# A change to a kernel

A Trainium2 kernel in raw Bass. Each change is traced through the code before it is run; then its result is given, and at the end why.

## The inputs

From the reference program:

~~~python
D_MODEL = 2048
BATCH = 1
SEQ = 256
DEPTH = 1
DEC_BATCH = 8
DEC_SEQ = 4
PAST_LEN = 2048
PAGE_SIZE = 128
D_MIX = D_MODEL
D_RG = D_MIX // 2
D_SC = D_MIX - D_RG
RG_HEADS = 16
RG_HEAD_DIM = D_RG // RG_HEADS
RG_CONV_W = 4
RG_C = 8.0
SC_GROUPS = 16
SC_CONV_W = 3
D_IN = 2 * D_RG + 3 * D_SC
N_MEM = 256
XA_HEADS = 4
XA_HEAD_DIM = D_MODEL // XA_HEADS
N_GROUPS = 4
EXPERTS_PER_GROUP = 4
N_EXPERTS = N_GROUPS * EXPERTS_PER_GROUP
TOP_K = 2
D_FF = D_MODEL // 4
EPS = 1e-6
kernel_name = "hymba_rglru_shortconv_memxattn_hmoe_step"
~~~

The reference program's inputs, by name, type and shape:

~~~text
x_prompt: float32 [1, 256, 2048]
x_sample: float32 [8, 4, 2048]
state_rglru_h: float32 [1, 8, 1024]
state_rglru_conv: float32 [1, 8, 3, 1024]
state_sconv: float32 [1, 8, 2, 1024]
cache_mem_k: float32 [1, 8, 256, 4, 512]
cache_mem_v: float32 [1, 8, 256, 4, 512]
mem_prompt: float32 [1, 256, 2048]
norm_mix: float32 [1, 2048]
w_in: float32 [1, 2048, 5120]
rg_conv_w: float32 [1, 4, 1024]
rg_conv_b: float32 [1, 1024]
rg_w_a: float32 [1, 16, 64, 64]
rg_b_a: float32 [1, 1024]
rg_w_x: float32 [1, 16, 64, 64]
rg_b_x: float32 [1, 1024]
rg_lambda: float32 [1, 1024]
sc_conv_w: float32 [1, 3, 1024]
norm_rg_out: float32 [1, 1024]
norm_sc_out: float32 [1, 1024]
w_out: float32 [1, 2048, 2048]
norm_xattn: float32 [1, 2048]
norm_mem: float32 [1, 2048]
xa_w_q: float32 [1, 2048, 2048]
xa_w_k: float32 [1, 2048, 2048]
xa_w_v: float32 [1, 2048, 2048]
xa_w_o: float32 [1, 2048, 2048]
norm_moe: float32 [1, 2048]
router_group_w: float32 [1, 2048, 4]
router_group_b: float32 [1, 4]
router_expert_w: float32 [1, 2048, 16]
router_expert_b: float32 [1, 16]
expert_w_gate: float32 [1, 16, 2048, 512]
expert_w_up: float32 [1, 16, 2048, 512]
expert_w_down: float32 [1, 16, 512, 2048]
norm_final: float32 [2048]
~~~

## The kernel

This version passes the check below. Parts that the changes do not touch are left out, as marked.

~~~python
import math
from contextlib import ExitStack
import numpy as np
import concourse.bass as bass
from concourse import mybir
ALU = mybir.AluOpType
ACT = mybir.ActivationFunctionType
AX = mybir.AxisListType
F32 = mybir.dt.float32
I32 = mybir.dt.int32
P = 128
D = 2048
DB = D // P
TP = 256
NB, ST = 8, 4
# ... lines 16 to 20 left out
NH = 4
HB = DB // NH
NG, EG = 4, 4
NE = NG * EG
TOP_K = 2
FF = D // 4
EPS = 1e-6
RG_C = 8.0
SCALE = 1.0 / math.sqrt(D // NH)
XP = TP + NB * (CW - 1 + ST) + CW - 1
XO = XP - (CW - 1)
UP = TP + NB * (SW - 1 + ST) + SW - 1
UO = UP - (SW - 1)
SLOTS = 8
TW = 512
KT = 4
RAW = 4
TH = T // 2
C = 64
NJ = 2 * -(-((TOP_K * T + NE * (C - 1)) // C) // 2)
NOWHERE = 1000
ROWS, _r = {}, 0
for _n, _c in (("norm_mix", 2), ("norm_xattn", 2), ("norm_mem", 2), ("norm_moe", 2), ("rg_conv_w", CW),
               ("rg_conv_b", 1), ("rg_b_a", 1), ("rg_b_x", 1), ("rg_lambda", 1), ("sc_conv_w", SW),
               ("norm_rg_out", 1), ("norm_sc_out", 1), ("state_rglru_conv", NB * (CW - 1)),
               ("state_rglru_h", NB), ("state_sconv", NB * (SW - 1)), ("norm_final", 2)):
    ROWS[_n] = _r
    _r += _c
NROWS = _r
S_CONV, S_H, S_SC = 0, (1 + NB) * (CW - 1), (1 + NB) * CW
NSTATE = S_SC + (1 + NB) * (SW - 1)
PE_EVENTS, MOE_SLOTS, REUSE = 11, 15, 12
HC = C // 2
# ... lines 54 to 60 stand in the diff
    TILE[_n] = _t
    _t += _c
UNIT, _u = {}, 0
for _n, _c in (("x", 1), ("pack", 1), ("h", 3), ("x_rest", 2), ("w_in", 8), ("mem", 2), ("gates", 2),
               ("w_mid", 4), ("gates_b", 2), ("w_last", 8),
               ("w_k", 3), ("mix_stat", 1), ("states", 1), ("w_k_last", 1), ("w_out", 8), ("w_q", 8),
               ("values", 8), ("heads", 2), ("w_o", 8), ("router", 1), ("logits", 1),
               ("places", 1), ("final_stat", 1), ("y", 3)):
    UNIT[_n] = _u
    _u += _c
# ... lines 71 to 77 stand in the diff
for _n, _c in (("w_in", 4), ("w_mid", 2), ("w_last", 4), ("w_out", 4), ("w_q", 4), ("w_o", 4)):
    GROUP[_n] = _g
    _g += _c
SUMS, _s = {}, 0
for _n, _c in (("w_in", 16), ("w_mid", 8), ("w_last", 16), ("w_k", 16), ("w_out", 16), ("w_q", 16), ("w_v", 16), ("w_o", 16)):
    SUMS[_n] = _s
    _s += _c
HREADY = {"w_in": 0, "w_mid": 0, "w_last": 0, "w_out": 1, "w_q": 2, "w_o": 3, "moe": 4, "final": 5}
CACHE_SLOTS = 7
KEYS = [[2, 3]] + [[4 + 4 * s, 7 + 4 * s] for s in range(NB - 1)]
VALUES = [[5 + 4 * s, 6 + 4 * s] for s in range(NB - 1)] + [[4 * NB, 4 * NB + 1]]
PROMPT_KEYS, PROMPT_VALUES = [0, 1], 4 * NB + 2
class Count:
    def __init__(self, sem):
        self.sem, self.n, self.i, self.per = sem, 0, None, 0
    def tick(self, ins, by=1):
        ins.then_inc(self.sem, by)
        self.n += by
        return ins
    def value(self, n=None):
        n = self.n if n is None else n
        return n if self.i is None else n + self.i * self.per
    def enter(self, i, per):
        self.i, self.per, self.start = i, per, self.n
    def leave_dynamic(self, times):
        assert self.n - self.start == self.per, (self.n - self.start, self.per)
        self.n, self.i = self.start, times
    def leave(self, times):
        assert self.n - self.start == self.per, (self.n - self.start, self.per)
        self.n = self.start + times * self.per
        self.i = None
def build(nc, a, o):
    ctx = ExitStack()
    with ctx:
# ... lines 112 to 122 left out
        mT = sb("mT", [P, DB, NM])
# ... lines 124 to 128 left out
        ones = sb("ones", [P, P])
# ... lines 130 to 135 left out
        rbias = sb("rbias", [P, NG + NE])
# ... lines 137 to 183 left out
        lg, at = cut(0, 3, NG + NE)
        gt, at = cut(at, 3, 20 * 4)
        same_logit, at = cut(at, NG + NE)
        gate16, at = cut(at, 3, NE)
        mask16, at = cut(at, 3, NE)
        posm, at = cut(at, 3, NE)
        w4, at = cut(at, 4)
        tab, at = cut(at, 6, NE)
        cmp, at = cut(at, NX, NE)
# ... lines 193 to 206 left out
        xe, at = cut(at, DB, 2 * C)
        y_pair, at = cut(at, D)
        pick, at = cut(at, 3, 2 * C)
# ... lines 210 to 212 left out
        before, at = cut(at, P)
        before_rep, at = cut(at, P)
        place_iota, at = cut(at, 2, C)
        token_no, at = cut(at, 4)
        actT, at = cut(at, 2, KT, C)
# ... lines 218 to 229 left out
        slot_token = tiles[0:1, SLOTS * KT * TW:SLOTS * KT * TW + 4 * C].bitcast(I32)
# ... lines 231 to 242 left out
        unit_done = sem("unit_done")
# ... lines 244 to 254 left out
        dve_step, pool_step = sem("dve_step"), sem("pool_step")
# ... lines 256 to 272 left out
        pick_ready, silu_ready = sem("pick_ready"), sem("silu_ready")
# ... lines 274 to 294 left out
        def read_out(eng, u, i=None, per=0):
            eng.wait_ge(half_free[u % 2], plus(2 * (u // 2) + 2, i, per))
        def after_event(eng, e, i=None, per=0):
            eng.wait_ge(unit_done, plus(e + 1, i, per))
        def after_tile(eng, t, i=None, per=0):
            eng.wait_ge(tile_used, plus(t + 1, i, per))
        def bank(u, b):
            return ps[:, 4 * (u % 2) + b, :]
# ... lines 303 to 316 left out
        def quarter_blocks(t):
            w = tile_of(t).rearrange("p (kp kk) (mp mm n) -> p kk mm kp mp n", kk=2, mp=2, mm=2)
            return [[w[:, kk, mm] for kk in range(2)] for mm in range(2)]
# ... lines 320 to 362 left out
        slot_sums = ps[0:1, 6, 3 * P:3 * P + 2 * C]
        place_sums = lambda c: bank(UNIT["places"], 1 + c // 2)[:, c % 2 * P:c % 2 * P + NE]
        first_slot_sums = bank(UNIT["places"], 2)[0:1, P:P + 2 * C]
        first_slot_roots = ps[0:C, 1, 0:2]
        slot_roots = ps[0:C, 6, T + 4:T + 6]
# ... lines 368 to 378 left out
        def slot_row(p, first, n):
            return slot_token[0:1, bass.ds(p % 2 * (2 * C) + first, n)]
# ... lines 381 to 387 left out
        def _(sp):
# ... lines 389 to 486 left out
            sp.dma_start(wr[:, :, NG:NG + NE], a["router_expert_w"][0].rearrange("(b p) g -> p b g", p=P)).then_inc(wr_loaded, 16)
# ... lines 488 to 492 left out
            def moe_load(m, src, i=None):
                if m >= MOE_SLOTS:
                    sp.wait_ge(tile_used, plus(TILE["moe"] + m - moe_lag(m) + 1, i, 24))
                elif m >= 14:
                    sp.wait_ge(tile_used, TILE["moe"])
# ... lines 498 to 505 left out
                else:
                    sp.wait_ge(tile_used, TILE["moe"] - RAW + 1 + (0, 1, 1, 2, 2, 3, 3)[m - 5])
# ... lines 508 to 518 left out
            def expert(g):
                return sp.value_load(expert_of[0:1, bass.ds(g, 1)], min_val=0, max_val=NE - 1)
            n_loops = sp.value_load(loops[0:1, 0:1], min_val=NE // 2 - 1, max_val=NJ // 2 - 1)
# ... lines 522 to 530 left out
            for c in range(3):
                read_out(sp, UNIT["y"] + c)
# ... lines 533 to 539 left out
        def _(pool):
# ... lines 541 to 546 left out
            nc.gpsimd.memset(ones[:, :], 1.0).then_inc(consts_set, 1)
# ... lines 548 to 551 left out
            nc.gpsimd.affine_select(out=seq_select[:, :], in_=ones[:, 0:NH * NB], compare_op=ALU.is_gt, fill=0.0, base=1,
# ... lines 553 to 604 left out
            nc.gpsimd.affine_select(out=before[:, :], in_=ones[:, :], compare_op=ALU.is_gt, fill=0.0, base=0,
                                    pattern=[[1, P]], channel_multiplier=-1).then_inc(consts_set, 1)
            nc.gpsimd.iota(place_iota[:, :, :], pattern=[[0, 2], [1, C]], base=0, channel_multiplier=0,
# ... lines 608 to 610 left out
            nc.gpsimd.tensor_copy(before_rep[0:NB * ST, :].rearrange("p (r t) -> p r t", r=4),
                                  before[0:NB * ST, 0:NB * ST].unsqueeze(1).broadcast_to([NB * ST, 4, NB * ST])
# ... lines 613 to 617 left out
            def gather(p, s, slots):
                for first in range(0, slots, 16):
                    at = C * s + first
# ... lines 621 to 628 left out
            n_loops = pool.value_load(loops[0:1, 0:1], min_val=NE // 2 - 1, max_val=NJ // 2 - 1)
            with pool.Fori(0, n_loops) as i:
                pool.wait_ge(slots_out, plus(2, i, 1))
                after_tile(pool, TILE["moe"] + 7, i, 24)
                gather(i + 1, 0, C)
                after_tile(pool, TILE["moe"] + 15, i, 24)
                gather(i + 1, 1, C)
        @block.tensor
        def _(pe):
            mm = nc.tensor.matmul
            def turn(u, src_of, rows, blocks=DB):
                start_unit(pe, u)
                for b in range(blocks):
                    t = nc.tensor.transpose(bank(u, b // 4)[:, b % 4 * P:b % 4 * P + rows], src_of(b),
                                            ident[0:rows, 0:rows])
                t.then_inc(unit_done, 1)
# ... lines 645 to 649 left out
            def turn_scaled(u, src, scale, rows):
                start_unit(pe, u)
                for b in range(DB):
                    m = mm(bank(u, b // 4)[:, b % 4 * P:b % 4 * P + rows], src[:, b * P:(b + 1) * P], scale,
                           start=True, stop=True)
                m.then_inc(unit_done, 1)
# ... lines 656 to 664 left out
            def stat(name, parts, squares, partial, i=None, per=0, groups=True):
                u = UNIT[name]
                start_unit(pe, u, i, per)
                for b, (w, sq, blocks, n) in enumerate(parts):
                    for k in blocks:
# ... lines 670 to 674 left out
                        m = mm(bank(u, b)[c:c + 32, 0:n], w[:, :], sq[:, k, :], start=(k < blocks[0] + 4),
                               stop=(k > blocks[-1] - 4))
                m.then_inc(unit_done, 1)
                pe.wait_ge(partial_ready, partial[1])
                for b, (w, sq, blocks, n) in enumerate(parts):
                    m = mm(bank(u, 2 + b)[:, 0:n], ones[:, :], rstd[:, partial[2] + b, 0:n], start=True, stop=True)
                m.then_inc(unit_done, 1)
            def project_tile(name, j, h, sums, i=None):
# ... lines 683 to 690 left out
                for mp in range(2):
                    if g == 0:
                        start_unit(pe, u + mp, i, 4)
                    def product(x, w, rhs, kp, first):
                        return mm(one(u + mp, x, TH), w[:, kp, mp, :], rhs, start=(first and g == 0 and kp == 0),
# ... lines 696 to 716 left out
            def gates(h):
                for n in range(2):
                    u = gates_unit(h, n)
                    start_unit(pe, u)
                    for b in range(HG):
                        m = mm(bank(u, b)[:, 0:XO], wbd[:, n, HG * h + b, :], xc[:, HG * h + b, :], start=True, stop=True)
                    m.then_inc(unit_done, 1)
# ... lines 724 to 734 left out
            def project_memory(name, j, parts):
# ... lines 736 to 740 left out
                def product(x, own, w, kp, first):
                    return mm(one(u, x, TW // 2), own, w[:, kp, :], start=(first and g == 0 and kp == 0),
# ... lines 743 to 772 left out
            for b in range(GB):
                t = nc.tensor.transpose(bank(u, b // 4)[0:NSTATE, b % 4 * P:b % 4 * P + P], states[:, b, :], ident[:, :])
            t.then_inc(unit_done, 1)
# ... lines 776 to 779 left out
            for j in range(16):
                project_tile("w_q", j, h_res, h_sums_q)
                if j == 3:
                    for k in range(DB):
# ... lines 784 to 786 left out
                        m = mm(spare_bank(0)[c:c + 32, :], mean_d[:, :], sq_res[:, k, :], start=(k < 4), stop=(k >= DB - 4))
                    m.then_inc(unit_done, 1)
                if j == 4:
                    pe.wait_ge(partial_ready, 2)
                    mm(spare_bank(1), ones[:, :], rstd[:, 0, :], start=True, stop=True).then_inc(unit_done, 1)
# ... lines 792 to 803 left out
            def score_prompt(c):
                for h in range(NH):
                    for k in range(HB):
                        m = mm(prompt_scores(c)[:, h // 2, h % 2 * NM:(h % 2 + 1) * NM],
                               qT[:, HB * h + k, c * P:(c + 1) * P], kT[:, HB * h + k, :], start=(k == 0), stop=(k == HB - 1))
                m.then_inc(scored, 1)
            def score_sequence(s):
                wait_turns(pe, 8 * (s + 2))
                pe.wait_ge(scores_out, 2 + s)
                for k in range(HB):
                    for h in range(NH):
                        m = mm(attention_bank(2)[32 * h:32 * h + 32, 0:NM], qT[:, HB * h + k, TP:T], kT[:, HB * h + k, :],
# ... lines 816 to 823 left out
            def weigh(s):
# ... lines 825 to 829 left out
                for c in range(2):
                    for h in range(NH):
                        m = mm(attention_bank(3)[32 * h:32 * h + 32, :], pT[:, c, 32 * h:32 * h + 32],
# ... lines 833 to 842 left out
            def head(h):
# ... lines 844 to 850 left out
                for b in range(HB):
                    for mc in range(2):
                        own = (cache_tile(PROMPT_VALUES)[:, TW * (2 * mc + h) + b * P:TW * (2 * mc + h) + (b + 1) * P] if h < 2
                               else kv_stage[:, h % 2, mc, b * P:(b + 1) * P])
                        m = mm(heads_banks(h)[:, b, :], own, pT_prompt[:, mc, TP * h:TP * (h + 1)],
# ... lines 856 to 865 left out
            for mp in range(2):
                read_out(pe, group_unit("w_q", 3, mp))
# ... lines 868 to 917 left out
            def route(g):
                pe.wait_ge(h_ready, 4 * HREADY["moe"] + g + 1)
                for k in range(4 * g, 4 * g + 4):
                    c = 32 * (k % 4)
                    mm(bank(u, 0)[c:c + 32, 0:T], wr[:, k, :], hT[:, k, :], start=(k < 4), stop=(k >= DB - 4))
                pe.wait_ge(squares_ready, 5 + g + 1)
                for k in range(4 * g, 4 * g + 4):
                    c = 32 * (k % 4)
                    m = mm(bank(u, 1)[c:c + 32, 0:T], mean_d[:, :], sq_res[:, k, :], start=(k < 4), stop=(k >= DB - 4))
                return m
            own_rows = (P, P, NB * ST)
            start_unit(pe, u)
            for g in range(4):
                m = route(g)
            m.then_inc(unit_done, 1)
            def keep_running(b, times):
                for n in range(times):
                    wait_moe_tile(pe, n // KT)
                    mm(ps[:, b, :], ident[:, :], moe_tile(n // KT)[:, n % KT * TW:(n % KT + 1) * TW], start=True, stop=True)
            def pick_rows(n):
                if n >= 3:
                    pe.wait_ge(rows_moved, n - 2)
                for b in range(2):
                    for old in range(KT):
                        m = mm(ps[P // KT * old:P // KT * (old + 1), ROWS_BANK[n] + b, 0:T], row_select[:, 2 * (n % 2) + b, :],
                               hT[:, KT * (n // 2) + old, :], start=True, stop=True)
                m.then_inc(rows_picked, 1)
            u = UNIT["logits"]
            start_unit(pe, u)
            pe.wait_ge(consts_set, 12)
            pick_rows(0)
            pe.wait_ge(logits_in, 1)
            pe.wait_ge(stat_out, 1)
            for c in range(3):
                own = rstd[:, 0, c * P:(c + 1) * P] if c < 2 else rstd[:, 1, 0:P]
                mm(bank(u, 2)[:, 32 * c:32 * c + NG + NE], own, same_logit[:, :], start=True, stop=True)
                m = mm(bank(u, 2)[:, 32 * c + 20:32 * c + 21], stat_sum[:, c * P:(c + 1) * P], ones[:, 0:1], start=True, stop=True)
# ... lines 955 to 962 stand in the diff
            pe.wait_ge(consts_set, 12)
            pe.wait_ge(mask_ready, 1)
            for c in range(3):
                for k in range(c + 1):
                    n = own_rows[k]
# ... lines 968 to 977 stand in the diff
                    m = mm(out, token_no[0:n, c:c + 1], pick[0:n, c, :], start=(c == 0), stop=(c == 2))
                m.then_inc(unit_done, 1)
            def take_roots(out):
                for s in range(2):
                    for c in range(3):
                        n = own_rows[c]
                        m = mm(out[:, s:s + 1], pick[0:n, c, C * s:C * s + C], h_rstd[0:n, c:c + 1], start=(c == 0), stop=(c == 2))
                return m
# ... lines 986 to 991 stand in the diff
                for g in groups:
                    wait_moe_tile(pe, t + 2 * g, i)
                    wait_moe_tile(pe, t + 2 * g + 1, i)
                    for k in range(KT):
                        b = KT * g + k
                        for n in range(2):
                            m = mm(ps[C * n:C * n + C, BRANCH_BANK + s, :], xe[:, b, C * s:C * s + C],
                                   moe_tile(t + 2 * g + n).rearrange("p (k n) -> p k n", k=KT)[:, k, :],
                                   start=(b == 0), stop=(b == DB - 1))
                    m.then_inc(tile_used, 2)
            def place():
                for c in range(3):
                    n = own_rows[c]
                    mm(ps[:, PLACE_BANK, T:T + 2], pick[0:n, c, :], job_gate[0:n, c, :], start=(c == 0), stop=(c == 2))
                for c in range(3):
                    n = own_rows[c]
                    nc.tensor.transpose(ps[:, PLACE_BANK, c * P:c * P + n], pick[0:n, c, :], ident[0:n, 0:n])
            def turn_act():
                for k in range(KT):
                    m = mm(ps[:, ACT_BANK, k * C:(k + 1) * C], act_nat[0:C, k * P:(k + 1) * P], ident[0:C, 0:C],
                           start=True, stop=True)
                m.then_inc(unit_done, 1)
            def scatter(u, i):
                if u < 2:
                    pe.wait_ge((y_low_out, y_high_out)[u], plus(1, i, 1))
                    pe.wait_ge(place_out, plus(1, i, 1))
                else:
                    pe.wait_ge(residual_added, plus(8 + u - 1, i, 8))
                for n in range(2):
                    j = 2 * u + n
                    m = mm(ps[:, 2 * (u % 2) + n, 0:T], y_pair[:, j * P:(j + 1) * P], spread[:, :], start=True, stop=True)
                m.then_inc(unit_done, 1)
            def second_branch(t, n, i, scattered):
# ... lines 1025 to 1029 left out
                if scattered:
                    scatter(4, i)
                branch(1, t, i, range(1, 2))
                if scattered:
                    scatter(5, i)
                branch(1, t, i, range(2, 4))
                pe.wait_ge(pick_ready, plus(n // 2 + 1, i, 1))
                take_roots(slot_roots)
                number_slots(slot_sums)
                if scattered:
                    scatter(6, i)
# ... lines 1041 to 1043 left out
                if scattered:
                    scatter(7, i)
            def down(i, last=False):
                pe.wait_ge(act_out, plus(2, i, 2))
                for k in range(KT):
                    for s in range(2):
                        wait_moe_tile(pe, 16 + 2 * k + s, i)
                    for b in range(4):
                        if k == 0 and b % 2 == 0:
                            pe.wait_ge(residual_added, plus(8 - 1 + b // 2, i, 8))
                        for s in range(2):
                            m = mm(ps[C * s:C * s + C, b, :], actT[:, s, k, :],
# ... lines 1056 to 1060 left out
            keep_running(3, WARM)
            take_roots(first_slot_roots).then_inc(unit_done, 1)
# ... lines 1063 to 1068 left out
            n_loops = pe.value_load(loops[0:1, 0:1], min_val=NE // 2 - 1, max_val=NJ // 2 - 1)
            read_out(pe, UNIT["places"])
            second_branch(8, 2, None, False)
            with pe.Fori(0, n_loops) as i:
                down(i)
                pe.wait_ge(xe_ready, plus(3, i, 2))
                for g in range(4):
                    branch(0, 24, i, range(g, g + 1))
                    scatter(g, i)
# ... lines 1078 to 1081 left out
            for q in range(4):
# ... lines 1083 to 1089 left out
                for b in range(4):
                    j = 4 * q + b
                    m = mm(ps[:, 4 * ((q + 1) % 2) + b, 0:T], y_pair[:, j * P:(j + 1) * P], spread[:, :], start=True, stop=True)
                m.then_inc(unit_done, 1)
            pe.wait_ge(last_added, 3)
            u = UNIT["final_stat"]
            own_tokens = (P, P, NB * ST)
            def turn_final(c, blocks):
                rows = own_tokens[c]
                for b in blocks:
                    m = nc.tensor.transpose(bank(UNIT["y"] + c, b // 4)[0:rows, b % 4 * P:(b % 4 + 1) * P],
                                            hT[:, b, c * P:c * P + rows], ident[:, :])
                return m
            def sum_squares(g):
                pe.wait_ge(squares_ready, 9 + g + 1)
                for k in range(4 * g, 4 * g + 4):
                    c = 32 * (k % 4)
                    m = mm(bank(u, 0)[c:c + 32, 0:T], mean_d[:, :], sq_final[:, k, :], start=(k < 4), stop=(k >= DB - 4))
# ... lines 1108 to 1115 left out
            m.then_inc(unit_done, 1)
            pe.wait_ge(h_ready, 4 * HREADY["final"] + 4)
            pe.wait_ge(last_gained, 4)
            turn_final(0, range(12, DB)).then_inc(unit_done, 1)
            turn_final(1, range(4, DB))
            pe.wait_ge(final_sum_out, 1)
            for c in range(3):
                m = mm(bank(u, 0)[0:own_tokens[c], 384 + c:385 + c], stat_sum[:, c * P:c * P + own_tokens[c]], ones[:, 0:1],
                       start=True, stop=True)
            m.then_inc(unit_done, 1)
            pe.wait_ge(final_root, 1)
            turn_final(1, range(4)).then_inc(unit_done, 1)
            read_out(pe, UNIT["y"])
            turn_final(2, range(DB)).then_inc(unit_done, 1)
        @block.scalar
        def _(act):
# ... lines 1132 to 1141 left out
            def scaled_out(name, u, dst, rows):
                for b in range(GB):
                    r = ROWS[name] + 1
                    m = fn(dst[:, GB + b, 0:rows], bank(u, 2 + b // 4)[:, b % 4 * P:b % 4 * P + rows], ACT.Copy,
                           scale=vec[:, b, r:r + 1])
                m.then_inc(half_free[u % 2], 1)
            read_out(act, UNIT["pack"])
# ... lines 1149 to 1163 left out
            def to_padded(dst, name, g, lead):
                for mp in range(2):
# ... lines 1166 to 1169 left out
                    for b in range(2):
                        m = copy(sample_cols(own[:, b, lead + TP:], lead, ST),
                                 bank(u, b)[:, TP:T].rearrange("p (b t) -> p b t", t=ST))
# ... lines 1173 to 1179 left out
            def gates(h):
                for n, (dst, bias) in enumerate(((gr, "rg_b_a"), (gi, "rg_b_x"))):
                    u = gates_unit(h, n)
                    after_event(act, EVENT["gates"] + 2 * h + n)
                    for b in range(HG):
                        c = ROWS[bias]
                        m = fn(dst[:, b, :], bank(u, b)[:, 0:XO], ACT.Sigmoid, bias=vec[:, HG * h + b, c:c + 1])
# ... lines 1187 to 1209 left out
            def store_memory(n, g):
# ... lines 1211 to 1216 left out
                read_out(act, u)
# ... lines 1218 to 1229 left out
            read_out(act, u)
# ... lines 1231 to 1242 left out
            def squares(first, dst):
                for g in range(4):
                    for mp in range(2):
                        read_out(act, first + 2 * g + mp)
# ... lines 1247 to 1258 left out
                act.wait_ge(max_ready, 1 + c)
                for h in range(NH):
                    n = NH * c + h
                    m = fn(pr_prompt[:, n, :], prompt_scores(c)[:, h // 2, h % 2 * NM:(h % 2 + 1) * NM], ACT.Exp,
                           bias=st_prompt[:, 1, n:n + 1], scale=SCALE, accum_out=st_prompt[:, 2, n:n + 1])
                m.then_inc(scores_out, 1)
            keys_out(8, range(8))
            act.wait_ge(states_stored, 16 * 6)
            for s in range(NB):
                act.wait_ge(max_ready, 3 + s)
                fn(pr[:, :], attention_bank(2)[:, 0:NM], ACT.Exp, bias=st[:, 1:2], scale=SCALE,
                   accum_out=st[:, 2:3]).then_inc(scores_out, 1)
                if s < NB - 1:
                    keys_out(8 * (s + 2), range(6))
                    if s == NB - 2:
                        keys_out(8 * (s + 2), range(6, 8))
                    if s % 2 == 0:
                        store_memory(1, s // 2)
                    if s < NB - 2:
                        keys_out(8 * (s + 2), range(6, 8))
            squares(UNIT["w_o"], sq_res)
            fn(job_gate[:, 0, 0:1], consts[:, 0:1], ACT.Sqrt).then_inc(root_loaded, 1)
            u = UNIT["router"]
            after_event(act, EVENT["router"])
            copy(stat_sum[:, 0:TP], bank(u, 1)[:, 0:TP])
            copy(stat_sum[:, TP:TP + P].rearrange("p (r t) -> p r t", r=4),
                 bank(u, 1)[:, TP:T].unsqueeze(1).broadcast_to([P, 4, NB * ST])).then_inc(stat_out, 1)
            u = UNIT["logits"]
            after_event(act, EVENT["logits"])
            fn(h_rstd[:, 0:3], bank(u, 2)[:, 0:96].rearrange("p (c n) -> p c n", n=32)[:, :, 20], ACT.Sqrt,
               bias=consts[:, 0:1]).then_inc(token_root, 1)
            def slots_numbered(sums, e, i, p):
                after_event(act, e, i, PE_EVENTS)
# ... lines 1292 to 1303 stand in the diff
            for s, parts in enumerate([[(POOL_SLOTS, 16), (POOL_SLOTS + 16, ACT_SLOTS - POOL_SLOTS - 16)], [(HC, 16), (HC + 16, 16)]]):
                for first, n_slots in parts:
                    at = C * s + first
                    for n, token in enumerate(tokens_of_slots(mybir.EngineType.Activation, 0, at, n_slots)):
                        m = copy(xe[:, :, at + n:at + n + 1], h_rows[:, :, bass.ds(token, 1)])
                m.then_inc(xe_second_part, 1)
            def lower(dst, first):
                return dst.rearrange("p (a b) -> p a b", a=4)[:, 0:2, :], ps[:, first:first + 2, :]
            def gate_branch(t, s, n, i):
                act.wait_ge(slot_root_out, plus(n, i, 1))
                after_tile(act, TILE["moe"] + t + 7, i, 24)
                fn(silu[0:C, :], ps[0:C, 4 + s, :], ACT.Silu, scale=slot_root[0:C, s:s + 1]).then_inc(silu_ready, 1)
            def place_read(e, i):
                after_event(act, e, i, PE_EVENTS)
                for s in range(2):
                    copy(place_gate[C * s:C * s + C, 0:1], ps[C * s:C * s + C, 6, T + s:T + s + 1])
                copy(spread[:, :], ps[:, 6, 0:T]).then_inc(place_out, 1)
            def lower_y(i):
                after_tile(act, TILE["moe"] + 16 + 7, i, 24)
                act.wait_ge(place_out, plus(1, i, 1))
                dst, src = lower(y_pair, 0)
                fn(dst, src, ACT.Copy, scale=place_gate[:, 0:1]).then_inc(y_low_out, 1)
            after_event(act, EVENT["root_0"])
            roots_out(first_slot_roots)
            gate_branch(0, 0, 1, None)
            gate_branch(8, 1, 1, None)
            slots_numbered(slot_sums, EVENT["moe_0"] + 1, None, 1)
            act.wait_ge(silu_ready, 2)
            roots_out(slot_roots)
            place_read(EVENT["moe_0"] + 2, None)
            act.wait_ge(jobs_ready, 2)
            n_loops = act.value_load(loops[0:1, 0:1], min_val=NE // 2 - 1, max_val=NJ // 2 - 1)
            with act.Fori(0, n_loops) as i:
# ... lines 1337 to 1339 left out
                slots_numbered(slot_sums, EVENT["moe"] + 7, i, i + 2)
                act.wait_ge(silu_ready, plus(4, i, 2))
                roots_out(slot_roots)
                place_read(EVENT["moe"] + 10, i)
# ... lines 1344 to 1354 left out
            u = UNIT["final_stat"]
            after_event(act, EVENT["final_sum"], n_loops, PE_EVENTS)
            copy(stat_sum[:, 0:T], bank(u, 0)[:, 0:T]).then_inc(final_sum_out, 1)
            act.wait_ge(final_root_loaded, 1)
            after_event(act, EVENT["final_stat"], n_loops, PE_EVENTS)
            fn(final_rstd[:, 0:2], bank(u, 0)[:, 384:386], ACT.Sqrt, bias=consts[:, 0:1]).then_inc(half_free[u % 2], 2)
            own = slice(0, NB * ST)
            fn(final_rstd[own, 2:3], bank(u, 0)[own, 386:387], ACT.Sqrt, bias=consts[own, 0:1]).then_inc(final_root, 1)
            act.wait_ge(final_rstd_ready, 1)
            for c in range(3):
                rows = P if c < 2 else NB * ST
                u = UNIT["y"] + c
                after_event(act, EVENT["y_rest"] + c - 1 if c else EVENT["y_0"], n_loops, PE_EVENTS)
# ... lines 1368 to 1370 left out
        def _(dve):
            step = Count(dve_step)
            v = nc.vector
            tt, ts, stt = v.tensor_tensor, v.tensor_scalar, v.scalar_tensor_tensor
# ... lines 1375 to 1377 left out
            def make_diag(c):
# ... lines 1379 to 1381 left out
                ts(diag[0:rows, c, 0:rows], ident[0:rows, 0:rows], token_rstd[0:rows, c:c + 1], None, ALU.mult
                   ).then_inc(diag_ready, 1)
            def scaled_out(name, u, dst, rows):
                gains = vec[:, :, ROWS[name]].rearrange("p (b k) -> p b k", k=4).unsqueeze(3).broadcast_to([P, 2, 4, rows])
# ... lines 1386 to 1396 left out
            read_out(dve, UNIT["pack"])
# ... lines 1398 to 1414 left out
            def memory_sums(g):
                a = mT[:, 4 * g:4 * g + 4, :].rearrange("p (kp kk) (mm n) -> p kk mm kp n", kk=2, mm=2)
# ... lines 1417 to 1422 left out
            def combine(u, n, ready, tmp, tmp2, a, b, c, d, e, g):
# ... lines 1424 to 1426 left out
                both = lambda x: x.unsqueeze(1).broadcast_to([P, 2, n])
# ... lines 1428 to 1447 left out
            for c in range(3):
                read_out(dve, UNIT["h"] + c)
# ... lines 1450 to 1455 left out
            stt(out=small[:, 0, :], in0=lam, scalar=-1.0, in1=lam, op0=ALU.mult, op1=ALU.max).then_inc(lam_in, 1)
# ... lines 1457 to 1466 left out
            for c in range(2):
                m = ts(diag[:, c, :], ident[:, :], token_rstd[:, 3 + c:4 + c], None, ALU.mult)
# ... lines 1469 to 1471 left out
            then(ts(S[2], S[1], 2.0, None, ALU.add))
# ... lines 1473 to 1475 left out
            then(ts(S[5], S[4], 1.0 / 17, None, ALU.mult))
            for n in (15, 13, 11, 9, 7, 5, 3):
                then(stt(out=S[5], in0=S[5], scalar=1.0 / n, in1=S[4], op0=ALU.add, op1=ALU.mult))
            then(stt(out=S[5], in0=S[5], scalar=1.0, in1=S[3], op0=ALU.add, op1=ALU.mult))
            then(ts(S[7], lam, -1.0, 0.0, ALU.mult, ALU.max))
            then(stt(out=S[5], in0=S[5], scalar=2.0, in1=S[7], op0=ALU.mult, op1=ALU.add))
            then(ts(S[6], S[5], -RG_C, None, ALU.mult))
            def conv(dst, src, n, w, taps, bias, first=0):
                for k in range(first, taps):
                    for b in range(GB):
                        wk = vec[:, b, ROWS[w] + k:ROWS[w] + k + 1]
                        if k:
                            m = stt(out=dst[:, b, :], in0=src[:, b, k:k + n], scalar=wk, in1=dst[:, b, :],
                                    op0=ALU.mult, op1=ALU.add)
                        elif bias:
                            m = ts(dst[:, b, :], src[:, b, 0:n], wk, vec[:, b, ROWS[bias]:ROWS[bias] + 1],
                                   ALU.mult, ALU.add)
                        else:
                            m = ts(dst[:, b, :], src[:, b, 0:n], wk, None, ALU.mult)
# ... lines 1495 to 1499 left out
            for g in range(2):
                for mp in range(2):
                    read_out(dve, group_unit("w_in", g, mp))
# ... lines 1503 to 1514 left out
            for c in range(2):
                read_out(dve, UNIT["mem"] + c)
            def recurrence_gates(h):
                read_out(dve, gates_unit(h, 0))
                read_out(dve, gates_unit(h, 1))
                for b in range(HG):
                    m = ts(gr[:, b, :], gr[:, b, :], small[:, 6, HG * h + b:HG * h + b + 1], None, ALU.mult)
                then(m)
                ts(gE[:, :, :], gr[:, :, :], -0.5, None, ALU.min).then_inc(clamp_ready, 1)
                then(ts(gr[:, :, :], gr[:, :, :], -0.5, None, ALU.max))
                then(ts(ge[:, :, :], gr[:, :, :], 1.0 / math.factorial(8), None, ALU.mult))
                for n in range(7, 0, -1):
                    then(stt(out=ge[:, :, :], in0=ge[:, :, :], scalar=1.0 / math.factorial(n), in1=gr[:, :, :],
                             op0=ALU.add, op1=ALU.mult))
            def recurrence_scan(h):
                dve.wait_ge(exp_ready, h + 1)
                then(stt(out=ge[:, :, :], in0=gE[:, :, :], scalar=consts[:, 2:3], in1=ge[:, :, :],
                         op0=ALU.subtract, op1=ALU.add))
                stt(out=gr[:, :, :], in0=ge[:, :, :], scalar=2.0, in1=ge[:, :, :], op0=ALU.add, op1=ALU.mult
                    ).then_inc(mult_in_ready, 1)
                then(ts(gE[:, :, :], ge[:, :, :], 1.0, None, ALU.add))
# ... lines 1536 to 1558 left out
            for g in range(2):
                for mp in range(2):
                    u = group_unit("w_last", 2 + g, mp)
                    combine_pair("w_last", 2 + g, mp)
                    read_out(dve, group_unit("w_last", g, mp))
# ... lines 1564 to 1567 left out
                    for b in range(2):
                        x = sample_cols(usc[:, b0 + b, SW - 1 + TP:], SW - 1, ST)
                        m = tt(x, x, bank(u, b)[:, TP:T].rearrange("p (b t) -> p b t", t=ST), ALU.mult)
                    m.then_inc(half_free[u % 2], 2)
            for mp in range(2):
                read_out(dve, group_unit("w_last", 3, mp))
# ... lines 1574 to 1598 left out
            read_out(dve, UNIT["mix_stat"])
            then(v.reciprocal(rstd[:, :, :], rstd[:, :, :]))
            for n, name in enumerate(("norm_rg_out", "norm_sc_out")):
                for b in range(GB):
                    x = hT[:, GB * n + b, :]
                    m = stt(out=x, in0=x, scalar=vec[:, b, ROWS[name]:ROWS[name] + 1], in1=rstd[:, n, :],
# ... lines 1605 to 1610 left out
            def add_residual(name, norm, dst, sums):
                for g in range(4):
# ... lines 1613 to 1618 left out
                    for mp in range(2):
                        read_out(dve, group_unit(name, g, mp))
                    for b in range(4 * g, 4 * g + 4):
                        m = ts(dst[:, b, :], xT[:, b, :], gain(norm, b), None, ALU.mult)
# ... lines 1623 to 1630 left out
            def evict_queries(g, scaled):
                for mp in range(2):
# ... lines 1633 to 1636 left out
                    if scaled:
                        tt(q, half(u, T, 2), rstd[:, 0, :].unsqueeze(1).broadcast_to([P, 2, T]), ALU.mult
# ... lines 1639 to 1646 left out
            for mp in range(2):
                read_out(dve, group_unit("w_q", 0, mp))
            tt(qT[:, 0:4, :], qT[:, 0:4, :], rstd[:, 0, :].unsqueeze(1).broadcast_to([P, 4, T]), ALU.mult
# ... lines 1650 to 1653 left out
            for c in range(2):
# ... lines 1655 to 1658 left out
                ts(st_prompt[:, 1, own], st_prompt[:, 0, own], -SCALE, None, ALU.mult).then_inc(max_ready, 1)
                dve.wait_ge(scores_out, 1 + c)
                then(v.reciprocal(st_prompt[:, 3, own], st_prompt[:, 2, own]))
                tt(pr_prompt[:, own, :], pr_prompt[:, own, :], st_prompt[:, 3, own].unsqueeze(2).broadcast_to([P, NH, NM]),
                   ALU.mult).then_inc(probs_scaled, 1)
            def softmax(s):
                dve.wait_ge(scored, 3 + s)
                then(v.tensor_reduce(st[:, 0:1], attention_bank(2)[:, 0:NM], AX.X, ALU.max))
                ts(st[:, 1:2], st[:, 0:1], -SCALE, None, ALU.mult).then_inc(max_ready, 1)
# ... lines 1668 to 1670 left out
                ts(pr[:, :], pr[:, :], st[:, 3:4], None, ALU.mult).then_inc(probs_scaled, 1)
# ... lines 1672 to 1718 left out
            v.memset(job_first[:, 0:NE], 0.0)
            v.memset(job_first[:, NJ:], float(NOWHERE))
            then(v.tensor_reduce(same_logit, ident[:, :].rearrange("p (j e) -> p e j", j=4)[:, 0:NG + NE, :], AX.X, ALU.add))
            def over(x, n):
                return x.broadcast_to([P, 3, n])
            def first_max(x, top, onehot, tmp):
                then(v.tensor_reduce(top, x, AX.X, ALU.max))
                then(tt(tmp, x, over(top, 4), ALU.is_equal))
                then(tt(tmp, tmp, w4.unsqueeze(1).broadcast_to([P, 3, 4]), ALU.mult))
                then(v.tensor_reduce(G(15, 1), tmp, AX.X, ALU.max))
                then(tt(onehot, tmp, over(G(15, 1), 4), ALU.is_equal))
            u = UNIT["router"]
            after_event(dve, EVENT["router"])
            v.tensor_copy(rstd[:, 1, 0:P].rearrange("p (r t) -> p r t", r=4),
                          bank(u, 0)[:, TP:T].unsqueeze(1).broadcast_to([P, 4, NB * ST]))
            v.tensor_copy(rstd[:, 0, :], bank(u, 0)[:, 0:T]).then_inc(logits_in, 1)
            dve.wait_ge(logits_in, 1)
            dve.wait_ge(stat_out, 1)
            dve.sem_inc(half_free[u % 2], 2)
            u = UNIT["logits"]
            dve.wait_ge(token_root, 1)
            then(v.reciprocal(h_rstd[:, 0:3], h_rstd[:, 0:3]))
            for c in range(3):
                m = stt(out=lg[:, c, :], in0=bank(u, 2)[:, 32 * c:32 * c + NG + NE], scalar=h_rstd[:, c:c + 1], in1=rbias[:, :],
                        op0=ALU.mult, op1=ALU.add)
            m.then_inc(half_free[u % 2], 2)
            read_out(dve, u)
            first_max(lg[:, :, 0:NG], G(0, 1), G(1), G(2))
            tt(G(3), lg[:, :, 0:NG], over(G(0, 1), 4), ALU.subtract).then_inc(gate_in, 1)
            by_expert = gt[:, :, 4 * 5:4 * 9].rearrange("p c (g j) -> p c g j", g=NG)
            for c in range(3):
                m = tt(by_expert[:, c], lg[:, c, NG:].rearrange("p (g j) -> p g j", g=NG),
                       G(1)[:, c].unsqueeze(2).broadcast_to([P, NG, EG]), ALU.mult)
            then(m)
            for c in range(3):
                m = v.tensor_reduce(G(9)[:, c], by_expert[:, c].rearrange("p g j -> p j g"), AX.X, ALU.add)
            then(m)
            first_max(G(9), G(10, 1), G(11), G(2))
            then(stt(out=G(12), in0=G(11), scalar=-1e30, in1=G(9), op0=ALU.mult, op1=ALU.add))
            first_max(G(12), G(13, 1), G(14), G(2))
            tt(G(16, 1), G(13, 1), G(10, 1), ALU.subtract).then_inc(gate_in, 1)
            then(tt(G(2), G(11), G(14), ALU.add))
            for c in range(3):
                m = tt(mask16[:, c, :].rearrange("p (g j) -> p g j", g=NG), G(1)[:, c].unsqueeze(2).broadcast_to([P, NG, EG]),
                       G(2)[:, c].unsqueeze(1).broadcast_to([P, NG, EG]), ALU.mult)
            m.then_inc(mask_ready, 1)
            dve.wait_ge(consts_set, 10)
            u = UNIT["places"]
            after_event(dve, EVENT["places"])
            for c in range(3):
# ... lines 1769 to 1779 stand in the diff
                for n, token in enumerate(tokens_of_slots(mybir.EngineType.DVE, 0, first, min(16, C - first))):
                    at = first + n
                    m = v.tensor_copy(xe[:, :, at:at + 1], h_rows[:, :, bass.ds(token, 1)])
            m.then_inc(xe_third_part, 1)
            after_event(dve, EVENT["counts"])
            v.tensor_copy(tab[:, 0, :], bank(u, 3)[:, 0:NE]).then_inc(half_free[u % 2], 2)
            dve.wait_ge(gate_exp, 2)
            then(v.tensor_reduce(G(18, 1), G(4), AX.X, ALU.add))
            then(stt(out=G(18, 1), in0=G(17, 1), scalar=1.0, in1=G(18, 1), op0=ALU.add, op1=ALU.mult))
            then(v.reciprocal(G(18, 1), G(18, 1)))
            then(tt(G(11), G(11), over(G(18, 1), 4), ALU.mult))
            then(tt(G(18, 1), G(18, 1), G(17, 1), ALU.mult))
            then(tt(G(14), G(14), over(G(18, 1), 4), ALU.mult))
            then(tt(G(11), G(11), G(14), ALU.add))
            then(tt(G(11), G(11), h_rstd[:, 0:3].unsqueeze(2).broadcast_to([P, 3, 4]), ALU.mult))
            for c in range(3):
                m = tt(gate16[:, c, :].rearrange("p (g j) -> p g j", g=NG), G(1)[:, c].unsqueeze(2).broadcast_to([P, NG, EG]),
                       G(11)[:, c].unsqueeze(1).broadcast_to([P, NG, EG]), ALU.mult)
            then(m)
            dve.wait_ge(root_loaded, 1)
            for g in range(2):
                v.tensor_copy(job_gate[:, :, g:g + 1], gate16[:, :, g:g + 1])
            read_out(dve, u)
            counts, extra, ends, onesr = (tab[:, n, :] for n in range(4))
            v.memset(onesr, 1.0)
            then(ts(extra, counts, float(C), None, ALU.is_gt))
            for n in range(2, -(-T // C)):
                then(stt(out=extra, in0=counts, scalar=float(C * n), in1=extra, op0=ALU.is_gt, op1=ALU.add))
            then(v.tensor_tensor_scan(ends, onesr, extra, 0.0, ALU.mult, ALU.add))
            iota_g = place_iota[:, 0, 0:NX]
            then(ts(jt[:, 4, 0:NX // 2], iota_g[:, 0:NX // 2], 2.0, ends[:, NE - 1:NE], ALU.mult, ALU.is_lt))
            then(v.tensor_reduce(jt[:, 3, 0:1], jt[:, 4, 0:NX // 2], AX.X, ALU.add))
            ts(loops[0:1, 0:1], jt[0:1, 3, 0:1], float(NE // 2 - 1), None, ALU.add).then_inc(jobs_ready, 1)
            over_e = ends.unsqueeze(1).broadcast_to([P, NX, NE])
            then(tt(cmp[:, :, :], over_e, iota_g.unsqueeze(2).broadcast_to([P, NX, NE]), ALU.is_le))
            then(v.tensor_reduce(jt[:, 0, :], cmp[:, :, :], AX.X, ALU.add))
            then(tt(cmp[:, :, :], cmp[:, :, :], extra.unsqueeze(1).broadcast_to([P, NX, NE]), ALU.mult))
            then(v.tensor_reduce(jt[:, 1, :], cmp[:, :, :], AX.X, ALU.add))
            then(stt(out=jt[:, 2, :], in0=iota_g, scalar=1.0, in1=jt[:, 1, :], op0=ALU.add, op1=ALU.subtract))
            then(ts(jt[:, 3, :], jt[:, 0, :], float(NE), float(NOWHERE), ALU.is_ge, ALU.mult))
            then(stt(out=job_first[:, NE:NJ], in0=jt[:, 2, :], scalar=float(C), in1=jt[:, 3, :], op0=ALU.mult, op1=ALU.add))
            then(ts(jt[:, 0, :], jt[:, 0, :], float(NE - 1), None, ALU.min))
            v.tensor_copy(expert_of[0:1, 0:NE], place_iota[0:1, 0, 0:NE])
            v.tensor_copy(expert_of[0:1, NJ:], place_iota[0:1, 0, 0:2])
            v.tensor_copy(expert_of[0:1, NE:NJ], jt[0:1, 0, :]).then_inc(jobs_ready, 1)
            dve.wait_ge(jobs_ready, 2)
            n_loops = dve.value_load(loops[0:1, 0:1], min_val=NE // 2 - 1, max_val=NJ // 2 - 1)
            def make_picks(p):
                for s in range(2):
                    g = p * 2 + s
                    e = g if isinstance(g, int) else dve.value_load(expert_of[0:1, bass.ds(g, 1)], min_val=0, max_val=NE - 1)
# ... lines 1831 to 1833 left out
                    then(ts(shifted[:, s, 0:3], cols(posm).rearrange("p c o -> p (c o)"), first, None, ALU.subtract))
                    for c in range(3):
                        m = ts(pick[:, c, C * s:C * s + C], place_iota[:, 0, :], shifted[:, s, c:c + 1], None, ALU.is_equal)
                m.then_inc(pick_ready, 1)
            def upper(dst, first):
                return dst.rearrange("p (a b) -> p a b", a=4)[:, 2:4, :], ps[:, first + 2:first + 4, :]
            def turned_act(s, e, i):
                after_event(dve, e, i, PE_EVENTS)
                v.tensor_copy(actT[:, s, :, :].rearrange("p k c -> p (k c)"), ps[:, 7, 0:KT * C]).then_inc(act_out, 1)
            def product(t, s, n, i):
                after_tile(dve, TILE["moe"] + t + 7, i, 24)
                dve.wait_ge(silu_ready, plus(n, i, 2))
                tt(act_nat[0:C, :], silu[0:C, :], ps[C:2 * C, 4 + s, :], ALU.mult).then_inc(product_out, 1)
            def upper_y(i):
                after_tile(dve, TILE["moe"] + 16 + 7, i, 24)
                dve.wait_ge(place_out, plus(1, i, 1))
                dst, src = upper(y_pair, 0)
                ts(dst, src, place_gate[:, 0:1], None, ALU.mult).then_inc(y_high_out, 1)
# ... lines 1852 to 1857 left out
            turned_act(0, EVENT["moe_0"], None)
            make_picks(1)
            product(8, 1, 2, None)
            turned_act(1, EVENT["moe_0"] + 2, None)
            with dve.Fori(0, n_loops) as i:
                step.enter(i, 2)
                e = EVENT["moe"]
# ... lines 1865 to 1878 left out
            for b in (1, 3):
                dve.wait_ge(y_bank_done, b + 1)
                dve.wait_ge(place_out, plus(1, n_loops, 1))
                ts(y_pair[:, b * TW:(b + 1) * TW], ps[:, b, :], place_gate[:, 0:1], None, ALU.mult).then_inc(y_high_out, 1)
            for q in range(4):
                after_event(dve, EVENT["scatter"] + q, n_loops, PE_EVENTS)
# ... lines 1885 to 1888 left out
                for b in range(4 * q, 4 * q + 2):
                    m = ts(hT[:, b, :], xT[:, b, :], gain("norm_final", b), None, ALU.mult)
# ... lines 1891 to 1896 left out
            for c in range(3):
                rows = P if c < 2 else NB * ST
                u = UNIT["y"] + c
                after_event(dve, EVENT["y_rest"] + c - 1 if c else EVENT["y_0"], n_loops, PE_EVENTS)
                ts(y_nat[0:rows, c, 2 * TW:D].rearrange("p (a b) -> p a b", a=2),
# ... lines 1902 to 1928 left out
~~~

## The check

Each version is built for the chip and then run in the instruction-level simulator with its race detector on. The run must end, and the outputs must be finite and agree with the reference within bounds. A version can fail by a data race, a semaphore race, a deadlock, NaN or inf, wrong values, a read of memory that it has not written, or a refusal by the build. The simulator fills memory that was never written with NaN and refuses most reads of bytes that still belong to an earlier tile. The race detector takes semaphore waits and drains, with what follows from them, as order. Queue order serves between TensorE's matmuls and transposes, except in the row-tile case below; on another engine it does not order a compute instruction's write after an earlier compute instruction's read, whatever the distance. It also counts as data races, when nothing orders them, two engines on one PSUM bank and 32-partition quadrant, reads included; two matmuls from different row tiles of one tiling mode into one bank and quadrant; and two Pool instructions in which different Q7 cores both read or both write the same 16 partitions, the cores being counted from each operand's start partition. A wait on an engine's compute instruction covers its earlier compute instructions. Most reads of SBUF or PSUM bytes last written under another tensor's name are refused, padding included.

## Change 1, to the kernel above

~~~diff
--- before.py
+++ after.py
@@ -54,7 +54,7 @@
 POOL_SLOTS, ACT_SLOTS = 24, 48
 ROWS_BANK = (0, 6, 4, 0, 6, 4, 0, 2)
 NX = NJ - NE
-WARM = 4
+WARM = 3
 TILE, _t = {}, 0
 for _n, _c in (("w_in", 16), ("w_mid", 8), ("w_last", 16), ("w_k", 16), ("w_out", 16), ("w_q", 16),
                ("w_v", 16), ("w_o", 16), ("moe", 24)):
@@ -71,7 +71,7 @@
 EVENT, _e = {}, 0
 for _n, _c in (("x", 1), ("pack", 1), ("h", 3), ("x_rest", 2), ("mem", 2), ("gates", 4), ("mix_stat", 2),
                ("states", 1), ("xattn_stat", 2), ("router", 1), ("logits", 1),
-               ("places", 1), ("counts", 1), ("pick_0", 1), ("root_0", 1), ("moe_0", 3), ("moe", 0), ("scatter", 4), ("final_sum", 1), ("y_0", 1), ("final_stat", 1), ("y_rest", 2)):
+               ("places", 1), ("pick_0", 1), ("counts", 1), ("root_0", 1), ("moe_0", 3), ("moe", 0), ("scatter", 4), ("final_sum", 1), ("y_0", 1), ("final_stat", 1), ("y_rest", 2)):
     EVENT[_n] = _e
     _e += _c
 GROUP, _g = {}, 0
@@ -955,8 +955,6 @@
             m.then_inc(unit_done, 1)
             for n in range(1, 2 * KT - 1):
                 pick_rows(n)
-            read_out(pe, u)
-            pick_rows(2 * KT - 1)
             pe.wait_ge(rows_moved, 2 * KT - 2)
             u = UNIT["places"]
             start_unit(pe, u)
@@ -968,10 +966,8 @@
                     earlier = ones[0:n, :] if k < c else before[:, :] if c < 2 else before_rep[0:n, :]
                     m = mm(place_sums(c), earlier, mask16[0:n, k, :], start=(k == 0), stop=(k == c))
             m.then_inc(unit_done, 1)
-            for k in range(3):
-                n = own_rows[k]
-                m = mm(bank(u, 3)[:, 0:NE], ones[0:n, :], mask16[0:n, k, :], start=(k == 0), stop=(k == 2))
-            m.then_inc(unit_done, 1)
+            read_out(pe, UNIT["logits"])
+            pick_rows(2 * KT - 1)
             def number_slots(out):
                 for c in range(3):
                     n = own_rows[c]
@@ -986,6 +982,10 @@
             pe.wait_ge(tokens_numbered, 1)
             pe.wait_ge(pick_ready, 1)
             number_slots(first_slot_sums)
+            for k in range(3):
+                n = own_rows[k]
+                m = mm(bank(u, 3)[:, 0:NE], ones[0:n, :], mask16[0:n, k, :], start=(k == 0), stop=(k == 2))
+            m.then_inc(unit_done, 1)
             pe.wait_ge(rows_moved, 2 * KT)
             BRANCH_BANK, PLACE_BANK, ACT_BANK = 4, 6, 7
             def branch(s, t, i, groups=range(4)):
@@ -1292,12 +1292,15 @@
                 copy(slot_row(p, 0, 2 * C), sums).then_inc(slots_out, 1)
             def roots_out(roots):
                 copy(slot_root[0:C, :], roots).then_inc(slot_root_out, 1)
-            for n in range(2 * KT):
+            def rows_out(n):
                 act.wait_ge(rows_picked, n + 1)
                 copy(h_rows[:, 2 * n:2 * n + 2, :], ps[:, ROWS_BANK[n]:ROWS_BANK[n] + 2, 0:T]).then_inc(rows_moved, 1)
+            for n in range(2 * KT - 1):
+                rows_out(n)
             act.wait_ge(gate_in, 2)
             fn(G(4), G(3), ACT.Exp).then_inc(gate_exp, 1)
             fn(G(17, 1), G(16, 1), ACT.Exp).then_inc(gate_exp, 1)
+            rows_out(2 * KT - 1)
             slots_numbered(first_slot_sums, EVENT["pick_0"], None, 0)
             act.wait_ge(rows_moved, 2 * KT)
             act.wait_ge(slots_out, 1)
@@ -1769,11 +1772,12 @@
                 m = stt(out=posm[:, c, :], in0=place_sums(c), scalar=4.0 * NOWHERE, in1=mask16[:, c, :],
                         op0=ALU.add, op1=ALU.mult)
             then(m)
+            for g in range(2):
+                m = stt(out=pick[:, :, C * g:C * g + C], in0=place_iota[:, 0, :].unsqueeze(1).broadcast_to([P, 3, C]),
+                        scalar=4.0 * NOWHERE, in1=posm[:, :, g:g + 1].broadcast_to([P, 3, C]), op0=ALU.add, op1=ALU.is_equal)
+            m.then_inc(pick_ready, 1)
+            dve.wait_ge(pick_ready, 1)
             then(ts(posm[:, :, :], posm[:, :, :], -4.0 * NOWHERE, None, ALU.add))
-            for g in range(2):
-                for c in range(3):
-                    m = ts(pick[:, c, C * g:C * g + C], place_iota[:, 0, :], posm[:, c, g:g + 1], None, ALU.is_equal)
-            m.then_inc(pick_ready, 1)
             dve.wait_ge(slots_out, 1)
             dve.wait_ge(rows_moved, 2 * KT)
             for first in range(ACT_SLOTS, C, 16):
~~~

### Trace

1. The diff, hunk by hunk.
 - `WARM` goes from 4 to 3, which sets the trips of `keep_running(3, WARM)` (PSUM bank 3, moe tiles).
 - `EVENT` order becomes places, pick_0, counts, root_0 (values awaited on `unit_done`).
 - PE: `read_out(logits)` and `pick_rows(7)` (banks 2, 3) move behind the place sums. The counts matmuls into `bank(u, 3)` leave that spot.
 - PE: the counts matmuls return after `number_slots(first_slot_sums)`.
 - ACT: the eighth `h_rows` copy moves behind the two Exp instructions.
 - DVE: `pick` is built by two `scalar_tensor_tensor` from the unshifted `posm`, then comes a wait on `pick_ready`, then the in-place shift of `posm`.

2. Numbers. T = 288, C = 64, KT = 4. UNIT gives router 73, logits 74, places 75. So logits owns banks 0-3 and places owns 4-7. `place_sums` lie in banks 5, 5, 6, `first_slot_sums` in bank 6 columns 128-255, counts in bank 7, and `first_slot_roots` in bank 1.

3. `WARM`. Trips n = 0, 1, 2 all use tile 0, as n = 3 did, since n//4 = 0. No semaphore is incremented in the helper. Bank 3 was last read by the eighth row copy, and PE has passed `rows_moved` 8 before this point. The tile wait for tile 0 still occurs. Only a filler matmul is lost at this call.

4. Event numbering. PE increments `unit_done` after the place sums, at the end of `number_slots`, after counts, and after `take_roots(first_slot_roots)`. `pick_rows` increments `rows_picked`, not `unit_done`. The order places, pick_0, counts, root_0 matches the new table, and the total is unchanged, so later events and `PE_EVENTS` stay aligned.

5. Do the place sums now meet a bank still being read? Rows 0-6 use bank pairs 0, 6, 4, 0, 6, 4, 0. `pe.wait_ge(rows_moved, 2 * KT - 2)` means 6, which covers rows 0-5 and so the reads of banks 6/7 (row 4) and 4/5 (row 5). Row 6 may still be read in banks 0/1, which the place sums do not touch.

6. `pick_rows(7)` writes banks 2 and 3. Bank 2 held the logits, read by ACT's Sqrt (`token_root`) and by the three DVE `stt` writing `lg`. DVE waits `token_root` first, then increments `half_free[0]` by 2, and `read_out(pe, UNIT["logits"])` waits for it. The name is given explicitly because `u` is now places, so the right half is tested. DVE may be reading banks 5 and 6 meanwhile, which are other banks.

7. Could a new overlap hurt the operands of `pick_rows(7)`? It reads `row_select` and `hT` while DVE may now write `posm` and `pick`. Formerly the places event followed this pick. The printed lines change `hT` only in the final phase. The allocation of `row_select` is left out, so an overlay with `pick` or `posm` cannot be seen. No printed line shows one.

8. `number_slots` writes bank 6, partition 0, where DVE read `place_sums(2)`. DVE's chain is `then(m)` on the `posm` reads, then `pick`, then `pick_ready`. PE waits `pick_ready` 1, so those reads are over. Its first-matmul flag clears only bits of a finished group.

9. Counts into bank 7 now come after. Row 4's read of bank 7 is covered by `rows_moved` 6. While PE writes bank 7, ACT reads bank 6 (`slots_numbered`), a different bank. DVE reads bank 7 only after `EVENT["counts"]`, now placed after the counts matmuls.
 The later matmuls of the two branches go to banks 4 and 5: `rows_moved` covers the row reads there and `pick_ready` the reads of the place sums. `turn_act` uses bank 7, but needs DVE's product. DVE issues that after waiting for `tab`'s result through `read_out(dve, u)`.

10. Is `mask16` still intact at the later counts? `xe` copies by Pool, ACT and DVE may run beside it. `mask16` is cut between `gate16` and `posm`. `gate16` is written after DVE's `xe` part, and `posm` is read much later in `make_picks`, so both outlive the copies. A contiguous, far larger `xe` cannot cover only the piece between them. No printed DVE line rewrites `mask16`.

11. ACT order. Rows 0-6, `gate_in` 2, two Exps, row 7, slot numbers. Is there a cycle? `gate_in` 2 needs only DVE work after the logits and ACT's Sqrt (`token_root`), which ACT issues before the rows. DVE reaches `mask_ready` without row 7 or `gate_exp`. PE needs `rows_moved` 6 and `mask_ready`, then issues pick 7, whose own wait is `rows_moved` 5. ACT copies row 7, raising `rows_moved` to 8. DVE raises `pick_ready`, PE numbers the slots, ACT raises `slots_out` to 1, and DVE passes `slots_out` and `rows_moved` 8. PE's counts wait on nothing further. DVE then waits counts and `gate_exp` 2, already given. The chain ends.

12. Values of the new `pick`. Before the shift, `posm` = (place + 4000)·mask. For a masked token in place 5 it is 4005, and iota 5 + 4000 = 4005, which matches. At place 63 both are 4063. At place 64 or above nothing matches. An unmasked token has 0, never 4000 to 4063. These integers are exact in fp32. Old and new `pick` are the same. The third block (c = 2) is handled over all 128 rows, and `place_sums(2)` fills 128 partitions.

13. Operands. `out` is [P, 3, 64]. `in0` is `place_iota[:, 0, :]` spread to [P, 3, 64], and `in1` is a [P, 3, 1] slice broadcast to it. Both inputs are in SBUF, and their slices run over all partitions. The scalar is an immediate. `place_iota` is read after the places event, and PE passed `consts_set` 12 before that event, beside DVE's own wait.

14. DVE hazards. `posm` writes are waited by `then(m)` before the new reads. The in-place shift then overwrites `posm` which the two `stt` read, and queue order would not suffice. `dve.wait_ge(pick_ready, 1)` stands between, and the increment sits on the g = 1 instruction, covering g = 0. The first increment of `pick_ready` is this one, since `make_picks(1)` comes later on the same engine. The shift is itself wrapped in `then` before `make_picks` reads it.

15. `take_roots` writes bank 1, read by row 6. `rows_moved` 8 is passed first. `h_rstd` was completed before `pick_ready`.

16. Weighing. No printed fault remains. The riskiest new access is the in-place shift of `posm` behind the `pick` reads, closed by `dve.wait_ge(pick_ready, 1)`. Next is `pick_rows(7)` over bank 2, closed by the explicit logits `read_out`. A residue of doubt lies in the unseen placement of `row_select`. The forecast is that the version will pass.

Verdict before the run: it passes the check (chance of passing: 88 in 100).

### Result

The version passed the check.

## Why change 1 passed

A near version failed with a data race:

~~~text
RaceCondition: Single-core race (core 0)
WRITE(mT) without proper synchronization with prior op READ(mT) which is DVE instruction #817, but this WRITE is only synchronized with DVE instructions through #816.
Prior Instruction I-9636 : DVE TensorScalarPtr wait:S[dve_step]>=315 out=[dt.float32@A_set+8704:[[17088, 128], [128, 3], [1, 64]]] in=[dt.float32@A_set+16288:[[17088, 128], [0, 3], [1, 64]], 4000, dt.float32@mT_set+416:[[4096, 128], [16, 3], [0, 64]]] op0=AluOpType.add reverse0=False op1=AluOpType.is_equal reverse1=False apply_transpose=False is_tensor_scalar_addr=False is_scalar_tensor_tensor=True is_tensor_tensor_scan=False negate_second_output=False 
[cut]
~~~

From that version to this one:

~~~diff
--- before.py
+++ after.py
@@ -1777,4 +1777,5 @@
                         scalar=4.0 * NOWHERE, in1=posm[:, :, g:g + 1].broadcast_to([P, 3, C]), op0=ALU.add, op1=ALU.is_equal)
             m.then_inc(pick_ready, 1)
+            dve.wait_ge(pick_ready, 1)
             then(ts(posm[:, :, :], posm[:, :, :], -4.0 * NOWHERE, None, ALU.add))
             dve.wait_ge(slots_out, 1)
~~~

The easiest place to break was the in-place shift of `posm`. The change makes both `pick` instructions read the unshifted `posm`, and then `then(ts(posm[:, :, :], posm[:, :, :], -4.0 * NOWHERE, None, ALU.add))` overwrites it on the same engine. The check states that, outside TensorE, queue order does not order a compute instruction's write after an earlier compute instruction's read.

`dve.wait_ge(pick_ready, 1)` supplies that order. This is the first increment of `pick_ready`, it sits on the g = 1 instruction, and a wait on an engine's compute instruction covers its earlier compute instructions, so g = 0 is covered too.

The near version lacks only that line. Its message gives instruction #817 as a read at `mT_set+416` with steps 16 and 0. The printed cuts before `posm` add up to 60 + 240 + 20 + 48 + 48 = 416 elements, so this is the g = 0 read of `posm`. The write was synchronized only through #816. The message does not name the writing instruction; it is likely the shift that follows.

Values hold as well: a masked place 5 gives 4005 on both sides of `is_equal`, and an unmasked token gives 0, outside 4000 to 4063.

The trace in hindsight. The forecast was right. Step 14 decided it: it named the shift over the two reads, said queue order would not suffice, and closed it with the wait that the near version lacks. One sentence in step 7 is too wide: printed DVE lines also write `hT` at the mixer norms (`x = hT[:, GB * n + b, :]` with `m = stt(out=x, ...`), not only in the final phase. Those writes come long before `pick_rows(7)`, so the conclusion is not touched. Step 7 left the placement of `row_select` open, and step 10 argued the layout of `xe` from cuts partly left out; step 9 leans on DVE order whose lines are also partly left out. The pass settles these for the simulator only; a chip was not run.

To carry over. When a Vector instruction is moved so that it reads a slice of a buffer before an in-place update of the whole buffer on the same engine, check for a semaphore wait or an explicit drain between the last read and the update, and, for a wait, that its value cannot be met by an earlier increment.
